# A change to a kernel

A Trainium2 kernel in raw Bass. Each change is traced through the code before it is run; then its result is given, and at the end why.

## The inputs

From the reference program:

~~~python
D_MODEL = 1024
BATCH = 1
SEQ = 256
DEPTH = 1
DEC_BATCH = 8
DEC_SEQ = 4
PAST_LEN = 2048
PAGE_SIZE = 128
D_MIX = D_MODEL
D_RET = D_MIX // 2
D_MOBA = D_MIX - D_RET
RET_HEADS = 4
RET_DK = D_RET // RET_HEADS
RET_DV = D_RET // RET_HEADS
RET_CHUNK = 128
MOBA_HEADS = 8
MOBA_HD = D_MOBA // MOBA_HEADS
MOBA_BLOCK = 256
MOBA_TOPK = 3
MOBA_Q_BLOCK = 64
N_EXPERTS = 32
TOP_K = 4
D_FF = D_MODEL
SWIGLU_LIMIT = 7.0
SWIGLU_ALPHA = 1.702
ROPE_BASE = 10000.0
EPS = 1e-5
D_IN = 4 * D_RET + 3 * D_MOBA
SPLIT_POINTS = (D_RET, 2 * D_RET, 3 * D_RET, 4 * D_RET, 4 * D_RET + D_MOBA, 4 * D_RET + 2 * D_MOBA)
NEG = -1e30
kernel_name = 'hymba_retention_moba_moe_step'
_drawn_inputs = setup_inputs
def setup_inputs(seed: int = 0) -> dict:
    key = jax.random.key(seed)
    ks = jax.random.split(key, 18)
    f32 = jnp.float32
    n_pages = PAST_LEN // PAGE_SIZE
    n_used = DEC_BATCH * n_pages
    n_phys = n_used + n_used // 4
    def nrm(k, shape, s):
        return jax.random.normal(k, shape, f32) * s
    return {
        'x_prompt': nrm(ks[0], (BATCH, SEQ, D_MODEL), 1.0),
        'x_sample': nrm(ks[1], (DEC_BATCH, DEC_SEQ, D_MODEL), 1.0),
        'cache_k': nrm(ks[2], (DEPTH, n_phys, PAGE_SIZE, MOBA_HEADS, MOBA_HD), 1.0),
        'cache_v': nrm(ks[3], (DEPTH, n_phys, PAGE_SIZE, MOBA_HEADS, MOBA_HD), 1.0),
        'state_ret': nrm(ks[4], (DEPTH, DEC_BATCH, RET_HEADS, RET_DK, RET_DV), 0.3),
        'page_table': jax.random.permutation(ks[5], n_phys)[:n_used].reshape(DEC_BATCH, n_pages).astype(jnp.int32),
        'norm1_g': 1.0 + nrm(ks[6], (DEPTH, D_MODEL), 0.02),
        'w_in': nrm(ks[7], (DEPTH, D_MODEL, D_IN), D_MODEL ** -0.5),
        'ret_norm_g': 1.0 + nrm(ks[8], (DEPTH, D_RET), 0.02),
        'w_out': nrm(ks[9], (DEPTH, D_MIX, D_MODEL), D_MIX ** -0.5),
        'norm2_g': 1.0 + nrm(ks[10], (DEPTH, D_MODEL), 0.02),
        'router_w': nrm(ks[11], (DEPTH, D_MODEL, N_EXPERTS), D_MODEL ** -0.5),
        'router_b': nrm(ks[12], (DEPTH, N_EXPERTS), 0.01),
        'w_gate_up': nrm(ks[13], (DEPTH, N_EXPERTS, D_MODEL, 2 * D_FF), D_MODEL ** -0.5),
        'b_gate_up': nrm(ks[14], (DEPTH, N_EXPERTS, 2 * D_FF), 0.01),
        'w_down': nrm(ks[15], (DEPTH, N_EXPERTS, D_FF, D_MODEL), D_FF ** -0.5),
        'b_down': nrm(ks[16], (DEPTH, N_EXPERTS, D_MODEL), 0.01),
        'final_norm_g': 1.0 + nrm(ks[17], (D_MODEL,), 0.02),
    }
def setup_inputs(seed=0):
    import zlib
    import numpy as np
    out = dict(_drawn_inputs(seed))
    spreads = {}
    factors = {'b_gate_up': 8.0, 'b_down': 8.0, 'final_norm_g': 2.853}
    for name, (base, spread) in spreads.items():
        noise = np.random.default_rng([zlib.crc32(name.encode()), seed]).standard_normal(out[name].shape)
        drawn = base * np.exp(spread * noise) if base else spread * noise
        out[name] = __import__('jax').numpy.asarray(drawn.astype(out[name].dtype))
    for name, factor in factors.items():
        out[name] = (out[name] * factor).astype(out[name].dtype)
    return out
~~~

## The kernel

This version passes the check below. Parts that the changes do not touch are left out, as marked.

~~~python
from contextlib import ExitStack
import numpy as np
import concourse.bass as bass
from concourse import mybir
F32 = mybir.dt.float32
I32 = mybir.dt.int32
U32 = mybir.dt.uint32
ALU = mybir.AluOpType
ACT = mybir.ActivationFunctionType
AXX = mybir.AxisListType.X
P = 128
D = 1024
KC = D // P
LP = 256
NS = 32
SEQS = 8
PAGES = 16
TILES = 3
TOK = LP + NS
COLS = (P, P, NS)
E = 32
F2 = 2048
SLOTS = 64
PAIRS = E // 2
ROUNDS = -(-TOK // SLOTS)
EXTRA = 18
BIG = 1.0e4
NEG = -1.0e30
EPS = 1e-5
RH = 4
MH = 8
SCALE = 64 ** -0.5
KSCALE = 128 ** -0.5
LIMIT = 7.0
ALPHA = 1.702
LOGITS = (4, 6, 4)
HEADS0 = (0, 2, 4, 6, 1, 3, 5, 7)
HEADS1 = (0, 2, 1, 3, 4, 6, 5, 7)
GAMMA = [1.0 - 2.0 ** (-5 - h) for h in range(RH)]
def shape_constants():
    parts = []
    def put(name, a):
        full = np.zeros((P, a.shape[1]), np.float32)
        full[: a.shape[0]] = a
        parts.append((name, full))
    put("ident", np.eye(P))
    put("eps", np.full((P, 1), EPS))
    half = 64
# ... lines 49 to 57 left out
    n = np.arange(P)
    rel = n[None, :] - n[:, None]
    decay = [np.where(rel >= 0, np.exp(np.maximum(rel, 0) * g), 0.0) * KSCALE for g in lg]
    put("decay", np.concatenate(decay, 1))
    seq, step = np.arange(NS) // 4, np.arange(NS) % 4
    same = seq[:, None] == seq[None, :]
    srel = step[None, :] - step[:, None]
    put("decay_s", np.concatenate(
        [np.where(same & (srel >= 0), np.exp(np.maximum(srel, 0) * g), 0.0) * KSCALE for g in lg], 1))
    qd = np.zeros((P, TILES * RH))
    kd = np.zeros((P, TILES * RH))
    for t in range(TILES):
        m, chunk = (n, P) if t < 2 else (step, 4)
        qd[: len(m), t * RH:(t + 1) * RH] = np.exp((m[:, None] + 1.0) * lg)
        kd[: len(m), t * RH:(t + 1) * RH] = np.exp((chunk - 1.0 - m[:, None]) * lg) * KSCALE
    put("q_dec", qd)
    put("k_dec", kd)
    put("causal", np.where(n[None, :] <= n[:, None], 0.0, NEG))
    own = np.full((P, 2, NS), NEG)
    for g in range(2):
        for r in range(P):
            s, i = 4 * g + r // 32, r % 4
            own[r, g, 4 * s:4 * s + i + 1] = 0.0
    put("own_mask", own.reshape(P, -1))
    put("seq_mask", (seq[:, None] == np.arange(SEQS)[None]) * 1.0)
    valid = np.ones((P, TILES))
    valid[NS:, 2] = 0.0
    put("before8", np.tile(np.tril(np.ones((8, 8)), -1).reshape(1, 64), (P, 1)))
    put("valid", valid)
    first_late = sum(a.shape[1] for _, a in parts)
    put("iota", np.tile(np.arange(ROUNDS * SLOTS, dtype=np.float32), (P, 1)))
    put("earlier", np.triu(np.ones((P, P)), 1))
    put("ones", np.ones((P, P)))
    table, at = {"late": (first_late, 0)}, 0
    for name, a in parts:
        table[name] = (at, a.shape[1])
        at += a.shape[1]
    return table, np.ascontiguousarray(np.concatenate([a for _, a in parts], 1))
class Ring:
    def __init__(self, banks, full, empty):
        self.banks, self.full, self.empty, self.n, self.base = banks, full, empty, 0, 0
    def bank(self):
        return self.banks[self.n % 2]
    def wait_empty(self, pe):
        if self.n >= 2:
            pe.wait_ge(self.empty, self.base + (self.n - 1))
    def filled(self, instruction):
        instruction.then_inc(self.full, 1)
        self.n += 1
        return self.n
    def wait_full(self, eng):
        eng.wait_ge(self.full, self.base + (self.n + 1))
    def emptied(self, instruction):
        instruction.then_inc(self.empty, 1)
        self.n += 1
        return self.n
    def loop(self, base):
        self.base = base
    def leave(self, passes, per_pass):
        self.base = 0
        self.n += (passes - 1) * per_pass
def build_kernel(nc, t, table, outs):
    with ExitStack() as ctx:
        def sem(name):
            return ctx.enter_context(nc.semaphore(name))
        ncols = table["late"][0]
        late_cols = sum(c for _, c in table.values()) - ncols
        WORDS = 53176
        arena = ctx.enter_context(nc.sbuf_tensor("arena", [P, WORDS], F32))
        psum = ctx.enter_context(nc.psum_tensor("psum", [P, 8, 512], F32))
        def at(start, *dims):
            flat = arena[:, start:start + int(np.prod(dims))]
            if len(dims) == 1:
                return flat
            names = "abcd"[:len(dims)]
            return flat.rearrange(f"p ({' '.join(names)}) -> p {' '.join(names)}",
                                  **dict(zip(names, dims)))
# ... lines 135 to 137 left out
        DN = 16384
# ... lines 139 to 147 left out
        k_dec = at(DN + 5376, TILES, RH, P)
# ... lines 149 to 151 left out
        consts = at(C0, ncols)
        def const(name):
            a, n = table[name]
            return consts[:, a:a + n]
# ... lines 156 to 165 left out
        KV = cur; cur += 8192
        kv = at(KV, 4, 4, 512)
        HT = cur; cur += 2304
        h_t = at(HT, KC, TOK)
        Z = cur; cur += 4608
        z = at(Z, 3, TILES, 512)
        mv_s = at(cur, 512); cur += 512
        SR = cur; cur += 4096
        s_raw = at(SR, 2, PAGES * P)
        Q = cur; cur += 3328
# ... lines 176 to 178 left out
        MX = cur; cur += 2304
# ... lines 180 to 193 left out
        v_blk = at(SR, SEQS, P)
# ... lines 195 to 225 left out
        before = at(Q + 1114, 2, 64)
# ... lines 227 to 234 left out
        def late_const(name):
            a, n = table[name]
            return late[:, a - ncols:a - ncols + n]
        iota, earlier, ones = late_const("iota"), late_const("earlier"), late_const("ones")
# ... lines 239 to 241 left out
        AHEAD = 2
# ... lines 243 to 255 left out
        BLOCKS = [4, 5, 6, 0, 1, 2, 3]
        SLOT = [0, 1, 2, 0, 1, 2, 0]
# ... lines 258 to 265 left out
        a_full, a_empty, d_full, d_empty = map(sem, ("a_full", "a_empty", "d_full", "d_empty"))
        act_step, dve_step, pool_step = map(sem, ("act_step", "dve_step", "pool_step"))
# ... lines 268 to 275 left out
        rot_done, kdec_ready, qdec_ready, vblk_ready = map(sem, (
            "rot_done", "kdec_ready", "qdec_ready", "vblk_ready"))
# ... lines 278 to 300 left out
        mark = {}
        block = ctx.enter_context(nc.Block())
        def wait_all(engine, marks):
            for semaphore, value in marks:
                engine.wait_ge(semaphore, value)
        def extra_pairs(engine):
            engine.wait_ge(over_ready, 1)
            return engine.value_load(n_over_i[0:1, 0:1], min_val=0, max_val=EXTRA)
        def load_pages(engine, seqs, done, cache, g, i, wait):
            pages = {}
            for s in seqs:
                row = page_sb[0:1, bass.ds(i * 4 + PAGES * (4 * g + s), 4)]
                pages[s] = nc.values_load_multi_w_load_instructions(
                    row, engines=[engine.engine], min_val=0, max_val=n_phys - 1)[1]
            for j in range(4):
                wait(j)
                for s in seqs:
                    engine.dma_start(kv[:, j, s, :], cache[bass.ds(pages[s][j], 1)].rearrange("a p n -> p (a n)"))\
                        .then_inc(done[j], 16)
        SP_SEQS, POOL_SEQS = (0, 1, 2), (3,)
        def k_pages(engine, seqs, done, g, i):
            load_pages(engine, seqs, done, ck, g, i, lambda j: engine.wait_ge(
                d_full, i * 8 + (mark["k_base"] + 32 * g + 2 * j - 6)))
        @block.tensor
        def _(pe):
            A = Ring((0, 1), a_full, a_empty)
            V = Ring((2, 3), d_full, d_empty)
            mm, tr = nc.tensor.matmul, nc.tensor.transpose
            def transposes(ring, blocks, rows=P):
                ring.wait_empty(pe)
                b = ring.bank()
                col = 0
                for src in blocks:
                    m = src.shape[1]
                    last = tr(psum[0:m, b, col:col + rows], src, ident[0:rows, 0:rows])
                    col += rows
                return ring.filled(last)
            def project(b, after_first=lambda: None):
                w = win[:, b % 3]
                pe.wait_ge(win_in[b % 3], 16 * (b // 3 + 1))
# ... lines 341 to 361 left out
            def evacuated(marks):
                for ring, n in marks:
                    pe.wait_ge(ring.empty, n)
            def z_transposes(slot, sample_ring, before=()):
                got = []
                for tile, ring in ((0, A), (1, V), (2, sample_ring)):
                    r = COLS[tile]
                    n = transposes(ring, [z[0:r, slot, tile, c * P:(c + 1) * P] for c in range(4)], r)
                    got.append((ring, n))
                return got
# ... lines 372 to 408 left out
                    def scores(j):
                        pe.wait_ge(a_empty, i * 8 + (a0 + 2 * j + 2))
                        pe.wait_ge(d_empty, i * 8 + (v0 + 2 * j + 2))
                        if j == 0:
                            pe.wait_ge(s_evac, i + (4 * g + 1))
                        for c in range(4):
                            for s in range(4):
                                last = mm(psum[NS * s:NS * (s + 1), 4, P * j:P * (j + 1)],
                                          q_blk[:, 4 * g + s, c, :], kt_sb[:, j % 2, s, c, :],
                                          start=c == 0, stop=c == 3)
                        last.then_inc(qk_done, 1)
# ... lines 420 to 430 left out
            def p_transposes(v):
                g, q = v // 4, v % 4
                pe.wait_ge(probs_ready, g + 1)
                n = transposes(A, [s_raw[:, g, (4 * q + j) * P:(4 * q + j + 1) * P] for j in range(4)])
                mark[f"pt{v}"] = (a_full, n)
                return n
            def own_transposes(g):
                pe.wait_ge(own_probs, g + 1)
                V.wait_empty(pe)
                return V.filled(tr(psum[0:NS, V.bank(), 0:P], own_s[:, g, :], ident))
            def values(v, n_pt, n_own=None):
                g, q = v // 4, v % 4
                pe.wait_ge(a_empty, n_pt)
                if q == 0:
                    pe.wait_ge(d_empty, n_own)
                    pe.wait_ge(mvs_ready, 1)
                    for s in range(4):
                        mm(psum[NS * s:NS * (s + 1), 6 + g, :], pt_own[0:NS, g, NS * s:NS * (s + 1)],
                           mv_s[0:NS, :], start=True, stop=False, skip_group_check=True)
                for j in range(4):
                    pe.wait_ge(kv_in[j], 48 * 8 + 64 * (v + 1))
                    for s in range(4):
                        last = mm(psum[NS * s:NS * (s + 1), 6 + g, :],
                                  pt_sb[:, v % 2, j * P + NS * s:j * P + NS * (s + 1)],
                                  kv[:, j, s, :], start=False, stop=q == 3 and j == 3,
                                  skip_group_check=True)
                    last.then_inc(v_used, 1)
            def o_transposes(g):
                pe.wait_ge(o_norm, g + 1)
                n = transposes(V, [o_sb[g][:, c * P:(c + 1) * P] for c in range(4)])
                mark[f"o_t{g}"] = (d_full, n)
# ... lines 462 to 516 left out
            rt.append((A, transposes(A, [q_dec[:, 0, c, :] for c in range(4)])))
            rt.append((V, transposes(V, [q_dec[0:NS, 1, c, :] for c in range(4)], NS)))
            mark["ret_t"] = [(A.full, A.n), (V.full, V.n)]
            pt = p_transposes(5)
            values(5, pt)
            evacuated(rt)
            sc = []
            for tile in range(3):
                w = COLS[tile]
                lo = tile * P
                V.wait_empty(pe)
                for h in range(RH):
                    last = mm(psum[0:w, V.bank(), h * w:(h + 1) * w], rk_t[:, h, lo:lo + w],
                              rq_t[:, h, lo:lo + w], start=True, stop=True)
                sc.append(V.filled(last))
            pe.wait_ge(kdec_ready, 1)
            evacuated(rv)
            for tile, ring in ((0, A), (1, V)):
                ring.wait_empty(pe)
                for h in range(RH):
                    last = mm(psum[:, ring.bank(), h * P:(h + 1) * P], k_dec[:, tile, h, :],
                              z[:, 2, tile, h * P:(h + 1) * P], start=True, stop=True)
                n = ring.filled(last)
                if tile == 0:
                    n_st1 = n
                    mark["st1"] = (a_empty, n)
            def output_part(tile, half, bank, chunks):
                for k in chunks:
                    last = mm(psum[:, bank, :], mix_t[:, k, tile * P:(tile + 1) * P],
                              win[:, (7 + half) % 3, k, :], start=k == 4, stop=k == 3,
                              skip_group_check=True)
                return last
            def output_sample(half):
                A.wait_empty(pe)
                for k in range(KC):
                    for j in range(4):
                        last = mm(psum[NS * j:NS * (j + 1), A.bank(), 0:P], mix_t[:, k, LP:TOK],
                                  win[:, (7 + half) % 3, k, j * P:(j + 1) * P],
                                  start=k == 0, stop=k == KC - 1)
                mark[f"w_out_s{half}"] = (a_empty, A.filled(last))
            def retention_output(tile):
                A.wait_empty(pe)
                for h in range(RH):
                    o = psum[:, A.bank(), h * P:(h + 1) * P]
                    last = mm(o, sc_p[:, tile, h, :], z[:, 2, tile, h * P:(h + 1) * P],
                              start=True, stop=tile == 0, skip_group_check=True)
                    if tile == 1:
                        last = mm(o, qd_t[:, h, :], st1[:, h, :], start=False, stop=True,
                                  skip_group_check=True)
                mark["ret_out"] = (a_empty, A.filled(last))
            def sample_retention_output():
                A.wait_empty(pe)
                o = [psum[NS * h:NS * (h + 1), A.bank(), 0:P] for h in range(RH)]
                for h in range(RH):
                    mm(o[h], sc_s[0:NS, h, :], z[0:NS, 2, 2, h * P:(h + 1) * P],
                       start=True, stop=False, skip_group_check=True)
                for s in range(SEQS):
                    for h in range(RH):
                        last = mm(o[h], qdm_flat[:, h, NS * s:NS * (s + 1)], state[:, s, h, :],
                                  start=False, stop=s == SEQS - 1, skip_group_check=True)
                A.filled(last)
            pe.wait_ge(d_empty, sc[2])
            pe.wait_ge(state_in, 16)
            sample_retention_output()
            def sample_state(h):
                pe.wait_ge(vblk_ready, h + 1)
                for half in range(2):
                    V.wait_empty(pe)
                    last = mm(psum[:, V.bank(), :], k_dec[0:NS, 2, h, :],
                              v_blk[0:NS, 4 * half:4 * half + 4, :], start=True, stop=True)
                    V.filled(last)
                mark[f"vblk{h}"] = (V.full, V.n)
            attention, retention = range(4, 8), range(4)
            pe.wait_ge(s_evac, 9)
            evacuated(prompt_mix)
            pe.wait_ge(win_in[1], 16 * 3)
            sample_state(0)
            pt = p_transposes(6)
            values(6, pt)
            sample_state(1)
            output_part(0, 0, 4, attention)
            pe.wait_ge(a_empty, n_st1)
            retention_output(0)
            retention_output(1)
            pe.wait_ge(own_ready, 1)
            output_part(1, 0, 5, attention)
            sample_state(2)
            pe.wait_ge(o_norm, 1)
            pe.wait_ge(win_in[2], 16 * 3)
            output_part(0, 1, 6, attention)
            sample_state(3)
            pt = p_transposes(7)
            values(7, pt)
            pe.wait_ge(ret_ready, 1)
            ret_mix = []
            for tile, ring in ((0, A), (1, V), (2, A)):
                r = COLS[tile]
                ret_mix.append((ring, transposes(ring, [tmp[0:r, tile, c, :] for c in range(4)], r)))
            mark["ret_mix"] = [(r.full, n) for r, n in ret_mix]
            o_transposes(1)
            def logits(tile):
                w = COLS[tile]
                for k in range(KC):
                    last = mm(psum[0:w, LOGITS[tile], E * tile:E * (tile + 1)], h2_t[:, k, tile * P:tile * P + w],
                              rw[:, k, :], start=k == 0, stop=k == KC - 1)
                return last
            def norm_transposes(tile):
                for ring, k0 in ((A, 0), (V, 4)):
                    transposes(ring, [hn[:, tile, k * P:(k + 1) * P] for k in range(k0, k0 + 4)])
# ... lines 626 to 651 left out
            def count(tile, lhs, src, **flags):
                return mm(psum[:, 5, E * tile:E * (tile + 1)], lhs, picked[:, src, :],
                          skip_group_check=True, **flags)
# ... lines 655 to 660 left out
            count(1, earlier, 1, start=False, stop=True)
            count(2, ones, 1, start=False, stop=True).then_inc(rank_full, 1)
            def gather(n):
                pe.wait_ge(sel_ready, n + 1)
                for k in range(KC):
                    for tile in range(3):
                        last = mm(psum[:, 6 + k // 4, P * (k % 4):P * (k % 4 + 1)],
                                  hn[:, tile, k * P:(k + 1) * P],
                                  sel[:, tile].rearrange("p a b -> p (a b)"),
                                  start=tile == 0, stop=tile == 2)
                last.then_inc(xt_full, 1)
            def combine(m):
                pe.wait_ge(sgt_ready, m + 1)
                pe.wait_ge(out_ready, m * 2 + 1)
                for u in range(6):
                    tile, half = u // 2, u % 2
                    if u >= 2:
                        pe.wait_ge(comb_added, m * 6 + (u - 1))
                    w = COLS[tile]
                    mm(psum[0:w, 3 + half, :], sgt[:, P * tile:P * tile + w],
                       out2[:, 512 * half:512 * (half + 1)], start=True, stop=True)\
                        .then_inc(comb_full, 1)
            def pair(n, ahead):
                pe.wait_ge(xt_ready, n + (1 if ahead else 2))
                pe.wait_ge(esel_ready, n + (1 if ahead else 2))
# ... lines 686 to 759 left out
        def _(act):
            A = Ring((0, 1), a_full, a_empty)
            chain = [0]
            def link(ins):
                chain[0] += 1
                ins.then_inc(act_step, 1)
                act.wait_ge(act_step, chain[0])
            def copy(out, in_, scale=1.0):
                return nc.scalar.activation(out, in_, ACT.Copy, scale=scale)
            def evacuate(out, rows=P, width=512):
                A.wait_full(act)
                A.emptied(copy(out, psum[0:rows, A.bank(), 0:width]))
            def evacuate_sample(out):
                A.wait_full(act)
                for j in range(4):
                    ins = copy(out[:, P * j:P * (j + 1)], psum[NS * j:NS * (j + 1), A.bank(), 0:P])
                A.emptied(ins)
            def evacuate_scaled(dst, w, tile, chunks, gains):
                A.wait_full(act)
                for n, k in enumerate(chunks):
                    ins = copy(dst[:, k, tile * P:tile * P + w],
                               psum[:, A.bank(), n * w:(n + 1) * w], scale=gains[:, k:k + 1])
                A.emptied(ins)
            def evacuate_t(dst, tile):
                w = COLS[tile]
                A.wait_full(act)
                A.emptied(copy(dst[:, 0:4, tile * P:tile * P + w],
                               psum[:, A.bank(), 0:4 * w].rearrange("p (c w) -> p c w", c=4)))
            act.wait_ge(zeroed, 1)
            act.wait_ge(consts_in, 16)
            def square(tile):
                r = COLS[tile]
                act.wait_ge(x_in[tile], 16)
                link(nc.scalar.activation(at(MX, D)[0:r], x_sb[0:r, tile, :], ACT.Square,
                                          accum_out=stat[0:r, tile:tile + 1]))
            def square_root(tiles):
                nc.scalar.activation(stat[:, 3 + tiles.start:3 + tiles.stop], stat[:, tiles], ACT.Sqrt,
                                     scale=1.0 / D, bias=const("eps")).then_inc(x_rms, 1)
            square(2)
            square_root(slice(2, 3))
# ... lines 800 to 810 left out
            def evacuate_block(slot):
                A.wait_full(act)
                A.emptied(copy(z[:, slot, 0, :], psum[:, A.bank(), :], scale=stat[:, 6:7]))
# ... lines 814 to 832 left out
            def probabilities(g):
                act.wait_ge(soft_bias, g + 1)
                for b in range(8):
                    s = s_raw[:, g, 256 * b:256 * (b + 1)]
                    ins = nc.scalar.activation(s, s, ACT.Exp, bias=sm[:, g, 24 + b:25 + b],
                                               scale=SCALE, accum_out=sm[:, g, 40 + b:41 + b])
                ins.then_inc(probs_ready, 1)
                nc.scalar.activation(own_s[:, g, :], own_s[:, g, :], ACT.Exp,
                                     bias=sm[:, g, 32:33], scale=SCALE,
                                     accum_out=sm[:, g, 48:49]).then_inc(own_probs, 1)
            def evacuate_pt(v):
                if v >= 2:
                    act.wait_ge(v_used, 4 * (v - 1))
                evacuate(pt_sb[:, v % 2, :])
# ... lines 847 to 883 left out
            act.wait_ge(qdec_ready, 1)
            act.wait_ge(kdec_ready, 1)
            evacuate_sample(ret_o[0:NS, 2].rearrange("p h d -> p (h d)"))
            evacuate_pt(6)
# ... lines 888 to 893 left out
            nc.scalar.activation(stat[:, 36:48], stat[:, 24:36], ACT.Sqrt, scale=1.0 / P,
                                 bias=const("eps")).then_inc(std_ready, 1)
            evacuate_pt(7)
            evacuate_scaled(mix_t, P, 0, range(4), gain[:, 16:20])
            evacuate_scaled(mix_t, NS, 2, range(4), gain[:, 16:20])
            def root(n, tile):
                act.wait_ge(y_ready, n + 1)
                link(nc.scalar.activation(squares, y[:, tile, :], ACT.Square,
                                          accum_out=stat[:, 9 + tile:10 + tile]))
                nc.scalar.activation(stat[:, 12 + tile:13 + tile], stat[:, 9 + tile:10 + tile], ACT.Sqrt,
                                     scale=1.0 / D, bias=const("eps")).then_inc(y_std, 1)
            def scaled(n, tile):
                act.wait_ge(y_rstd, n + 1)
                copy(hn[:, tile, :], y[:, tile, :], scale=stat[:, 15 + tile:16 + tile])\
                    .then_inc(hn_ready, 1)
# ... lines 909 to 922 left out
            def gathered(n):
                act.wait_ge(xt_full, n + 1)
                for k in range(KC):
                    ins = copy(xt[:, k, :], psum[:, 6 + k // 4, P * (k % 4):P * (k % 4 + 1)],
                               scale=gain[:, 8 + k:9 + k])
                ins.then_inc(xt_ready, 1)
            def pair(n, ahead):
                for e in range(2):
                    act.wait_ge(glu_ready, n * 2 + (e + 1))
# ... lines 932 to 954 left out
            for tile in range(3):
# ... lines 956 to 958 left out
                nc.scalar.activation(stat[:, 53 + tile:54 + tile], stat[:, 50 + tile:51 + tile], ACT.Sqrt,
                                     scale=1.0 / D, bias=const("eps")).then_inc(sq_ready, 1)
        @block.vector
        def _(dve):
            V = Ring((2, 3), d_full, d_empty)
            v = nc.vector
            chain = [0]
            def link(ins):
                chain[0] += 1
                ins.then_inc(dve_step, 1)
                dve.wait_ge(dve_step, chain[0])
            def evacuate(out, rows=P, width=512):
                V.wait_full(dve)
                V.emptied(v.tensor_copy(out, psum[0:rows, V.bank(), 0:width]))
            def evacuate_sample(out):
                V.wait_full(dve)
                for j in range(4):
                    ins = v.tensor_copy(out[:, P * j:P * (j + 1)], psum[NS * j:NS * (j + 1), V.bank(), 0:P])
                V.emptied(ins)
            def evacuate_scaled(dst, w, tile, chunks, gains):
                V.wait_full(dve)
                for n, k in enumerate(chunks):
                    ins = v.tensor_scalar(dst[:, k, tile * P:tile * P + w],
                                          psum[:, V.bank(), n * w:(n + 1) * w],
                                          gains[:, k:k + 1], None, ALU.mult)
                V.emptied(ins)
            def evacuate_t(dst, tile):
                w = COLS[tile]
                V.wait_full(dve)
                V.emptied(v.tensor_copy(dst[:, 0:4, tile * P:tile * P + w],
                                        psum[:, V.bank(), 0:4 * w].rearrange("p (c w) -> p c w", c=4)))
# ... lines 990 to 999 left out
            def evacuate_block(slot):
                V.wait_full(dve)
                V.emptied(v.tensor_scalar(z[:, slot, 1, :], psum[:, V.bank(), :], stat[:, 7:8], None,
                                          ALU.mult))
# ... lines 1004 to 1012 left out
            v.tensor_tensor(own_s.rearrange("p g t -> p (g t)"), psum[:, 5, 0:2 * NS],
                            const("own_mask"), ALU.add).then_inc(own_ready, 1)
            for g in range(2):
                with dve.Fori(0, 4) as i:
# ... lines 1017 to 1023 left out
            def choose(g):
# ... lines 1025 to 1043 left out
                link(v.tensor_scalar(w[:, 32:33], w[:, 33:34], -SCALE, None, ALU.mult))
                v.tensor_scalar(bias, bias, w[:, 32:33], None, ALU.add).then_inc(soft_bias, 1)
            def normalise(g):
                dve.wait_ge(own_probs, g + 1)
                w = sm[:, g, :]
                link(v.reduce_sum(w[:, 49:50], w[:, 40:49], axis=AXX))
                link(v.reciprocal(w[:, 50:51], w[:, 49:50]))
                dve.wait_ge(v_used, 16 * (g + 1))
                v.tensor_scalar(o_sb[g], psum[:, 6 + g, :], w[:, 50:51], None, ALU.mult).then_inc(o_norm, 1)
            def heads_to_mix(g):
                V.wait_full(dve)
                ps = psum[:, V.bank(), :].rearrange("p (c s h i) -> p c s h i", c=4, s=4, h=MH)
                for c in range(4):
                    for u in range(2):
                        dst = mix_t[64 * u:64 * (u + 1), 4 + c, LP + 16 * g:LP + 16 * (g + 1)]
                        ins = v.tensor_copy(dst.rearrange("p (s i) -> p s i", s=4),
                                            ps[64 * u:64 * (u + 1), c, :, 2 * c + u, :])
                V.emptied(ins)
            def evacuate_own(g):
                evacuate(pt_own[0:NS, g, :], rows=NS, width=P)
# ... lines 1064 to 1068 left out
            for u in range(6):
# ... lines 1070 to 1074 left out
                else:
# ... lines 1076 to 1079 left out
                    ins = v.tensor_tensor(dst[:, :, 1, :], src[:, :, 1, :],
                                          causal.unsqueeze(1).broadcast_to([P, 2, P]), ALU.add)
                n = V.emptied(ins)
            dve.wait_ge(d_empty, n)
            v.reduce_max(pm[:, 0:8], s_prompt[:, 0:8, :], axis=AXX)
            link(v.reduce_max(pm[:, 8:16], s_prompt[:, 8:24, :].rearrange("p (h b) t -> p h (b t)", h=8), axis=AXX))
            v.tensor_scalar(pm[:, 16:32], pm[:, 0:16], -SCALE, None, ALU.mult).then_inc(p_bias, 1)
            dve.wait_ge(mk_stored, 32)
            evacuate_block(1)
            dve.wait_ge(p_exp, 1)
            link(v.reciprocal(pm[:, 48:64], pm[:, 32:48]))
            v.tensor_tensor(s_prompt[:, 0:8, :], s_prompt[:, 0:8, :],
                            pm[:, 48:56].unsqueeze(2).broadcast_to([P, 8, P]), ALU.mult)
            s1 = s_prompt[:, 8:24, :].rearrange("p (h b) t -> p h (b t)", h=8)
            v.tensor_tensor(s1, s1, pm[:, 56:64].unsqueeze(2).broadcast_to([P, 8, LP]), ALU.mult)\
                .then_inc(p_probs, 1)
            for u in range(1, 6, 2):
                evacuate(pt_prompt[:, 4 * u:4 * u + 4, :].rearrange("p b t -> p (b t)"))
            V.wait_full(dve)
            V.emptied(v.tensor_copy(mix_t[:, 6:8, 0:LP],
                                    psum[:, V.bank(), :].rearrange("p (c w) -> p c w", c=2)))
            choose(1)
            dve.wait_ge(mv_stored, 32)
            dve.wait_ge(mvs_ready, 1)
            evacuate_block(2)
            evacuate_sample(z[0:NS, 2, 2, :])
            evacuate_own(1)
            dve.wait_ge(rot_done, 1)
            evacuate_block(0)
            normalise(0)
            heads_to_mix(0)
            evacuate_t(rq_t, 1)
            evacuate_t(rk_t, 1)
            evacuate_t(rk_t, 2)
            dve.wait_ge(qdm_zero, 1)
            V.wait_full(dve)
            V.emptied(v.tensor_copy(
                qdm[:, :, :, 0:4],
                psum[:, V.bank(), 0:P].rearrange("p (h s i) -> p h s i", h=RH, s=SEQS)))
            for tile in range(2):
                V.wait_full(dve)
                V.emptied(v.tensor_tensor(sc_p[:, tile].rearrange("p h t -> p (h t)"), psum[:, V.bank(), :],
                                          const("decay"), ALU.mult))
            V.wait_full(dve)
            V.emptied(v.tensor_tensor(sc_s[0:NS].rearrange("p h t -> p (h t)"), psum[0:NS, V.bank(), 0:P],
                                      const("decay_s")[0:NS], ALU.mult))
            V.wait_full(dve)
            dve.wait_ge(*mark["st1"])
            for h in range(RH):
                ins = v.scalar_tensor_tensor(st2[:, h, :], st1[:, h, :], GAMMA[h] ** P,
                                             psum[:, V.bank(), h * P:(h + 1) * P], ALU.mult, ALU.add)
            dve.wait_ge(d_empty, V.emptied(ins))
            dve.sem_inc(st2_ready, 1)
            def new_states(h):
                for half in range(2):
                    V.wait_full(dve)
                    s = state[:, 4 * half:4 * half + 4, h, :]
                    V.emptied(v.scalar_tensor_tensor(
                        s, s, GAMMA[h] ** 4, psum[:, V.bank(), :].rearrange("p (s d) -> p s d", s=4),
                        ALU.mult, ALU.add))
            dve.wait_ge(state_in, 16)
            new_states(0)
            new_states(1)
            ro, tm = (w.rearrange("p t h d -> p (t h) d") for w in (ret_o, tmp))
            dve.wait_ge(*mark["ret_out"])
            red = pm[:, 0:12]
            link(v.reduce_sum(red, ro, axis=AXX))
            link(v.tensor_scalar(red, red, 1.0 / P, None, ALU.mult))
            link(v.tensor_tensor(ro, ro, red.unsqueeze(2).broadcast_to([P, 12, P]), ALU.subtract))
            link(v.tensor_tensor(tm, ro, ro, ALU.mult))
            link(v.reduce_sum(stat[:, 24:36], tm, axis=AXX))
            dve.sem_inc(var_ready, 1)
            new_states(2)
            dve.wait_ge(sig_ready, 1)
            zg = z[:, 0].rearrange("p t (h d) -> p (t h) d", h=RH)
            sg = sig_g.rearrange("p t h d -> p (t h) d")
            link(v.tensor_tensor(sg, sg, zg, ALU.mult))
            link(v.tensor_tensor(ro, ro, sg, ALU.mult))
            dve.wait_ge(std_ready, 1)
            link(v.reciprocal(red, stat[:, 36:48]))
            v.tensor_tensor(tm, ro, red.unsqueeze(2).broadcast_to([P, 12, P]), ALU.mult)\
                .then_inc(ret_ready, 1)
            new_states(3)
            dve.wait_ge(d_empty, V.n)
            dve.sem_inc(state_new, 1)
            normalise(1)
            evacuate_scaled(mix_t, P, 1, range(4), gain[:, 16:20])
            heads_to_mix(1)
            dve.wait_ge(y_in, 32)
            lo, hi = slice(0, 512), slice(512, D)
            def inverse(n, tile):
                dve.wait_ge(y_std, n + 1)
                v.reciprocal(stat[:, 15 + tile:16 + tile], stat[:, 12 + tile:13 + tile]).then_inc(y_rstd, 1)
            dve.wait_ge(wo_full, 1)
            v.tensor_tensor(y[:, 0, lo], psum[:, 4, :], y[:, 0, lo], ALU.add)
            dve.wait_ge(wo_full, 2)
            v.tensor_tensor(y[:, 0, hi], psum[:, 6, :], y[:, 0, hi], ALU.add).then_inc(y_ready, 1)
            inverse(0, 0)
# ... lines 1178 to 1190 left out
            def one_hot(n, slots, first, gated):
                dst = selg if gated else sel
                wide = [P, TILES, 2, SLOTS]
                r = rankm[:, :, bass.ds(first, 2)].unsqueeze(3).broadcast_to(wide)
                i = slots.unsqueeze(1).unsqueeze(1).broadcast_to(wide)
                if not gated:
                    v.tensor_tensor(dst, i, r, ALU.is_equal).then_inc(sel_ready, 1)
                    return
                v.tensor_tensor(dst, i, r, ALU.is_equal).then_inc(selg_eq, 1)
                dve.wait_ge(selg_eq, n + 1)
                w = gates[:, :, bass.ds(first, 2)].unsqueeze(3).broadcast_to(wide)
                v.tensor_tensor(dst, dst, w, ALU.mult).then_inc(selg_ready, 1)
# ... lines 1203 to 1252 left out
            def choose_bias(first):
                v.tensor_copy(esel, ident[:, bass.ds(first, 2)].unsqueeze(2).broadcast_to([P, 2, SLOTS]))\
                    .then_inc(esel_ready, 1)
            def pair(n, ahead):
                for e in range(2):
                    m = n * 2 + e
                    dve.wait_ge(gu_used, n * 16 + 8 * (e + 1))
                    u = psum[:, 0:2, :].rearrange("p b (f two) -> p b f two", two=2)
                    two = lambda w: w.rearrange("p (b f) -> p b f", b=2)
                    v.tensor_scalar(two(g_sb), u[:, :, :, 0], LIMIT, None, ALU.min).then_inc(glu_ready, 1)
                    v.tensor_scalar(two(l_sb), u[:, :, :, 1], LIMIT, -LIMIT, ALU.min, ALU.max)\
                        .then_inc(u_read, 1)
# ... lines 1265 to 1275 left out
            def added(n, units=range(6)):
                for i in units:
                    tile, half = i // 2, i % 2
                    w = COLS[tile]
                    dve.wait_ge(comb_full, n * 6 + (i + 1))
                    dst = y[0:w, tile, 512 * half:512 * (half + 1)]
                    v.tensor_tensor(dst, psum[0:w, 3 + half, :], dst, ALU.add).then_inc(comb_added, 1)
            dve.wait_ge(gt_full, 1)
            v.tensor_copy(sgt[0:E, :], psum[0:E, 2, 0:TILES * P]).then_inc(sgt_ready, 1)
# ... lines 1285 to 1329 left out
            def final_norm(tile):
                w = COLS[tile]
                dve.wait_ge(sq_ready, tile + 1)
                r = stat[:, 53 + tile:54 + tile]
                v.reciprocal(r, r).then_inc(f_rstd, 1)
                dve.wait_ge(f_rstd, tile + 1)
                v.scalar_tensor_tensor(y_out[0:w, tile, :], y[0:w, tile, :], r[0:w], f_gain[0:w, :],
                                       ALU.mult, ALU.mult).then_inc(yo_ready, 1)
# ... lines 1338 to 1344 left out
        def _(pool):
            g_ = nc.gpsimd
            chain = [0]
            def link(ins):
                chain[0] += 1
                ins.then_inc(pool_step, 1)
                pool.wait_ge(pool_step, chain[0])
# ... lines 1352 to 1365 left out
            def store(prompt, sampled, slot, done):
                pool.dma_start(prompt[0, 0].rearrange("(t p) h d -> p t (h d)", p=P),
                               z[:, slot, 0:2, :]).then_inc(done, 16)
                pool.dma_start(sampled[0].rearrange("s i h d -> (s i) (h d)"),
                               z[0:NS, slot, 2, :]).then_inc(done, 16)
            wait_all(pool, mark["z1"])
            store(outs[2], outs[5], 1, mk_stored)
            wait_all(pool, mark["z2"])
            g_.tensor_copy(mv_s[0:NS, :], z[0:NS, 2, 2, :]).then_inc(mvs_ready, 1)
            store(outs[3], outs[6], 2, mv_stored)
            for i in range(1, 4):
                k_pages(pool, POOL_SEQS, kv_pool_in, 0, i)
            with pool.Fori(0, 4) as i:
                k_pages(pool, POOL_SEQS, kv_pool_in, 1, i)
            cos, sin = (const(n).rearrange("p (t f) -> p t f", t=TILES).unsqueeze(2)
                        .broadcast_to([P, TILES, RH, 64]) for n in ("cos", "sin"))
            pool.wait_ge(tables_in, 16)
            wait_all(pool, mark["prompt_o"])
            t1, t2 = tmp[:, :, :, 0:64], tmp[:, :, :, 64:128]
            for slot, dst, waits in ((0, rot_q, mark["z3"]), (1, rot_k, mark["z4"])):
                wait_all(pool, waits)
                src = z[:, slot].rearrange("p t (h d) -> p t h d", h=RH)
                x1, x2 = src[:, :, :, 0:64], src[:, :, :, 64:128]
                o1, o2 = dst[:, :, :, 0:64], dst[:, :, :, 64:128]
                g_.tensor_tensor(t1, x2, sin, ALU.mult)
                g_.tensor_tensor(o1, x1, cos, ALU.mult)
                g_.tensor_tensor(t2, x1, sin, ALU.mult)
                link(g_.tensor_tensor(o2, x2, cos, ALU.mult))
                g_.tensor_tensor(o1, o1, t1, ALU.subtract)
                link(g_.tensor_tensor(o2, o2, t2, ALU.add))
                pool.sem_inc(rot_done, 1)
            qd = const("q_dec").rearrange("p (t h) -> p t h", t=TILES)
            kd = const("k_dec").rearrange("p (t h) -> p t h", t=TILES)
            g_.tensor_tensor(q_dec, rot_q[:, 1:3], qd[:, 1:3].unsqueeze(3).broadcast_to([P, 2, RH, P]),
                             ALU.mult).then_inc(qdec_ready, 1)
            g_.tensor_tensor(k_dec, rot_k, kd.unsqueeze(3).broadcast_to([P, TILES, RH, P]),
                             ALU.mult).then_inc(kdec_ready, 1)
            pool.wait_ge(*mark["block6"])
            link(g_.memset(qdm_flat.rearrange("p a b -> p (a b)"), 0.0))
            pool.sem_inc(qdm_zero, 1)
            pool.wait_ge(*mark["pt3"])
            wait_all(pool, mark["z5"])
            for h in range(RH):
                if h:
                    pool.wait_ge(*mark[f"vblk{h - 1}"])
                g_.tensor_tensor(v_blk[0:NS],
                                 z[0:NS, 2, 2, h * P:(h + 1) * P].unsqueeze(1).broadcast_to([NS, SEQS, P]),
                                 const("seq_mask")[0:NS].unsqueeze(2).broadcast_to([NS, SEQS, P]),
                                 ALU.mult).then_inc(vblk_ready, 1)
            pool.wait_ge(st2_ready, 1)
            pool.dma_start(outs[4][0, 0].rearrange("h k v -> k h v"), st2).then_inc(st2_stored, 16)
            pool.wait_ge(state_new, 1)
            pool.dma_start(outs[7][0].rearrange("s h k v -> k (s h) v"),
                           state.rearrange("p s h v -> p (s h) v")).then_inc(state_stored, 16)
            pool.wait_ge(*mark["pt7"])
            link(g_.memset(y[:, 2, :], 0.0))
            pool.sem_inc(y_zero, 1)
            wait_all(pool, mark["ret_mix"])
            link(g_.memset(lg.rearrange("p a b -> p (a b)"), 0.0))
            g_.memset(bgu, 0.0)
            g_.memset(sgt, 0.0)
            link(g_.memset(out2, 0.0))
            pool.sem_inc(moe_zero, 1)
            pool.wait_ge(*mark["w_out"])
            g_.memset(rankm.rearrange("p a b -> p (a b)"), BIG)
            link(g_.memset(gates.rearrange("p a b -> p (a b)"), 0.0))
            pool.sem_inc(moe_zero, 1)
        @block.sync
        def _(sp):
# ... lines 1435 to 1442 left out
            def load_block(b):
                if b >= 3:
                    sp.wait_ge(*mark[f"block{b - 3}"])
                src = w_in[:, :, 512 * BLOCKS[b]:512 * (BLOCKS[b] + 1)] if b < 7 else \
                    w_out[:, :, 512 * (b - 7):512 * (b - 6)]
                sp.dma_start(win[:, b % 3], src).then_inc(win_in[b % 3], 16)
# ... lines 1449 to 1463 left out
                def wait(j, v=v):
                    if v == 0:
                        sp.wait_ge(d_full, mark["k_base"] + 64 + 2 * j - 6)
                    else:
                        sp.wait_ge(v_used, 4 * (v - 1) + j + 1)
# ... lines 1469 to 1479 left out
            def load_gu(e, k, one=0):
                src = w_gu[e] if isinstance(e, int) else w_gu[bass.ds(e, 1)].rearrange("a d f -> (a d) f")
                src = src[P * k:P * (k + 1), :]
                if one and k < AHEAD:
                    sp.dma_start(gu_odd[k], src).then_inc(gu_odd_in[k], 16)
                else:
                    sp.dma_start(gu[:, k, :], src).then_inc(gu_in[k], 16)
            def load_dn(e, q):
                src = w_dn[e] if isinstance(e, int) else w_dn[bass.ds(e, 1)].rearrange("a d f -> (a d) f")
                sp.dma_start(dn[:, 2 * q:2 * q + 2, :],
                             src[2 * P * q:2 * P * (q + 1), :].rearrange("(m p) n -> p m n", p=P))\
                    .then_inc(dn_in[q], 16)
# ... lines 1492 to 1517 left out
            def load_gate_up(e, n, one, chunks):
                for k in chunks:
                    sp.wait_ge(gu_used, n * 16 + (8 * one + k - (15 if k < AHEAD else 7)))
                    load_gu(e, k, one)
            def load_down(e, n, one):
                for q in range(4):
                    sp.wait_ge(dn_used, n * 8 + (4 * one + q - 3))
                    load_dn(e, q)
# ... lines 1526 to 1532 left out
            def load_pair(e, n, following):
                load_gate_up(e, n, 0, others)
                load_gate_up(e + 1, n, 1, first)
                load_down(e, n, 0)
                load_gate_up(e + 1, n, 1, others)
                if following:
                    load_gate_up(e + 2, n + 1, 0, first)
                load_down(e + 1, n, 1)
# ... lines 1541 to 1563 left out
_INS = ["x_prompt", "x_sample", "cache_k", "cache_v", "state_ret", "page_table", "norm1_g", "w_in",
        "ret_norm_g", "w_out", "norm2_g", "router_w", "router_b", "w_gate_up", "b_gate_up",
        "w_down", "b_down", "final_norm_g"]
_OUTS = [(1, 256, 1024), (8, 4, 1024), (1, 1, 256, 8, 64), (1, 1, 256, 8, 64), (1, 1, 4, 128, 128),
         (1, 8, 4, 8, 64), (1, 8, 4, 8, 64), (1, 8, 4, 128, 128)]
def kernel(**inputs):
# ... lines 1570 to 1574 left out
    tensors = {name: nc.dram_tensor(name, a.shape, mybir.dt.from_np(a.dtype), kind="ExternalInput").ap()
               for name, a in arrays.items()}
    outs = [nc.dram_tensor(f"out_{i}", shape, F32, kind="ExternalOutput").ap()
# ... lines 1578 to 1582 left out
~~~

## The check

Each version is built for the chip and then run in the instruction-level simulator with its race detector on. The run must end, and the outputs must be finite and agree with the reference within bounds. A version can fail by a data race, a semaphore race, a deadlock, NaN or inf, wrong values, a read of memory that it has not written, or a refusal by the build. The simulator fills memory that was never written with NaN and refuses most reads of bytes that still belong to an earlier tile. The race detector takes semaphore waits and drains, with what follows from them, as order. Queue order serves between TensorE's matmuls and transposes, except in the row-tile case below; on another engine it does not order a compute instruction's write after an earlier compute instruction's read, whatever the distance. It also counts as data races, when nothing orders them, two engines on one PSUM bank and 32-partition quadrant, reads included; two matmuls from different row tiles of one tiling mode into one bank and quadrant; and two Pool instructions in which different Q7 cores both read or both write the same 16 partitions, the cores being counted from each operand's start partition. A wait on an engine's compute instruction covers its earlier compute instructions. Most reads of SBUF or PSUM bytes last written under another tensor's name are refused, padding included.

## Change 1, to the kernel above

~~~diff
--- before.py
+++ after.py
@@ -79,7 +79,7 @@
             s, i = 4 * g + r // 32, r % 4
             own[r, g, 4 * s:4 * s + i + 1] = 0.0
     put("own_mask", own.reshape(P, -1))
-    put("seq_mask", (seq[:, None] == np.arange(SEQS)[None]) * 1.0)
+    put("seq_mask", np.tile((seq[:, None] == np.arange(SEQS)[None]) * 1.0, (2, 1)))
     valid = np.ones((P, TILES))
     valid[NS:, 2] = 0.0
     put("before8", np.tile(np.tril(np.ones((8, 8)), -1).reshape(1, 64), (P, 1)))
@@ -529,7 +529,7 @@
                     last = mm(psum[0:w, V.bank(), h * w:(h + 1) * w], rk_t[:, h, lo:lo + w],
                               rq_t[:, h, lo:lo + w], start=True, stop=True)
                 sc.append(V.filled(last))
-            pe.wait_ge(kdec_ready, 1)
+            pe.wait_ge(kdec_ready, 2)
             evacuated(rv)
             for tile, ring in ((0, A), (1, V)):
                 ring.wait_empty(pe)
@@ -578,33 +578,33 @@
             pe.wait_ge(d_empty, sc[2])
             pe.wait_ge(state_in, 16)
             sample_retention_output()
-            def sample_state(h):
-                pe.wait_ge(vblk_ready, h + 1)
-                for half in range(2):
+            def sample_states(pair, half):
+                pe.wait_ge(vblk_ready, pair + 1)
+                for u in range(2):
+                    r = slice(NS * u, NS * (u + 1))
                     V.wait_empty(pe)
-                    last = mm(psum[:, V.bank(), :], k_dec[0:NS, 2, h, :],
-                              v_blk[0:NS, 4 * half:4 * half + 4, :], start=True, stop=True)
-                    V.filled(last)
-                mark[f"vblk{h}"] = (V.full, V.n)
+                    V.filled(mm(psum[:, V.bank(), :], k_dec[r, 2, 2 * pair + u, :],
+                                v_blk[r, 4 * half:4 * half + 4, :], start=True, stop=True))
+                mark[f"vblk{pair}"] = (V.full, V.n)
             attention, retention = range(4, 8), range(4)
             pe.wait_ge(s_evac, 9)
             evacuated(prompt_mix)
             pe.wait_ge(win_in[1], 16 * 3)
-            sample_state(0)
+            sample_states(0, 0)
             pt = p_transposes(6)
             values(6, pt)
-            sample_state(1)
+            sample_states(0, 1)
             output_part(0, 0, 4, attention)
             pe.wait_ge(a_empty, n_st1)
             retention_output(0)
             retention_output(1)
             pe.wait_ge(own_ready, 1)
             output_part(1, 0, 5, attention)
-            sample_state(2)
+            sample_states(1, 0)
             pe.wait_ge(o_norm, 1)
             pe.wait_ge(win_in[2], 16 * 3)
             output_part(0, 1, 6, attention)
-            sample_state(3)
+            sample_states(1, 1)
             pt = p_transposes(7)
             values(7, pt)
             pe.wait_ge(ret_ready, 1)
@@ -1102,7 +1102,12 @@
             dve.wait_ge(mv_stored, 32)
             dve.wait_ge(mvs_ready, 1)
             evacuate_block(2)
-            evacuate_sample(z[0:NS, 2, 2, :])
+            V.wait_full(dve)
+            for j in range(4):
+                if j % 2:
+                    v.tensor_copy(z[NS:2 * NS, 2, 2, P * j:P * (j + 1)], psum[NS * j:NS * (j + 1), V.bank(), 0:P])
+                ins = v.tensor_copy(z[0:NS, 2, 2, P * j:P * (j + 1)], psum[NS * j:NS * (j + 1), V.bank(), 0:P])
+            V.emptied(ins)
             evacuate_own(1)
             dve.wait_ge(rot_done, 1)
             evacuate_block(0)
@@ -1130,16 +1135,16 @@
                                              psum[:, V.bank(), h * P:(h + 1) * P], ALU.mult, ALU.add)
             dve.wait_ge(d_empty, V.emptied(ins))
             dve.sem_inc(st2_ready, 1)
-            def new_states(h):
-                for half in range(2):
+            def new_states(pair, half):
+                for h in (2 * pair, 2 * pair + 1):
                     V.wait_full(dve)
                     s = state[:, 4 * half:4 * half + 4, h, :]
                     V.emptied(v.scalar_tensor_tensor(
                         s, s, GAMMA[h] ** 4, psum[:, V.bank(), :].rearrange("p (s d) -> p s d", s=4),
                         ALU.mult, ALU.add))
             dve.wait_ge(state_in, 16)
-            new_states(0)
-            new_states(1)
+            new_states(0, 0)
+            new_states(0, 1)
             ro, tm = (w.rearrange("p t h d -> p (t h) d") for w in (ret_o, tmp))
             dve.wait_ge(*mark["ret_out"])
             red = pm[:, 0:12]
@@ -1149,7 +1154,7 @@
             link(v.tensor_tensor(tm, ro, ro, ALU.mult))
             link(v.reduce_sum(stat[:, 24:36], tm, axis=AXX))
             dve.sem_inc(var_ready, 1)
-            new_states(2)
+            new_states(1, 0)
             dve.wait_ge(sig_ready, 1)
             zg = z[:, 0].rearrange("p t (h d) -> p (t h) d", h=RH)
             sg = sig_g.rearrange("p t h d -> p (t h) d")
@@ -1159,7 +1164,7 @@
             link(v.reciprocal(red, stat[:, 36:48]))
             v.tensor_tensor(tm, ro, red.unsqueeze(2).broadcast_to([P, 12, P]), ALU.mult)\
                 .then_inc(ret_ready, 1)
-            new_states(3)
+            new_states(1, 1)
             dve.wait_ge(d_empty, V.n)
             dve.sem_inc(state_new, 1)
             normalise(1)
@@ -1400,18 +1405,24 @@
                              ALU.mult).then_inc(qdec_ready, 1)
             g_.tensor_tensor(k_dec, rot_k, kd.unsqueeze(3).broadcast_to([P, TILES, RH, P]),
                              ALU.mult).then_inc(kdec_ready, 1)
+            pool.wait_ge(kdec_ready, 1)
+            link(g_.tensor_copy(k_dec[NS:2 * NS, 2, 1::2, :], k_dec[0:NS, 2, 1::2, :]))
+            pool.sem_inc(kdec_ready, 1)
             pool.wait_ge(*mark["block6"])
             link(g_.memset(qdm_flat.rearrange("p a b -> p (a b)"), 0.0))
             pool.sem_inc(qdm_zero, 1)
             pool.wait_ge(*mark["pt3"])
             wait_all(pool, mark["z5"])
             for h in range(RH):
-                if h:
-                    pool.wait_ge(*mark[f"vblk{h - 1}"])
-                g_.tensor_tensor(v_blk[0:NS],
-                                 z[0:NS, 2, 2, h * P:(h + 1) * P].unsqueeze(1).broadcast_to([NS, SEQS, P]),
-                                 const("seq_mask")[0:NS].unsqueeze(2).broadcast_to([NS, SEQS, P]),
-                                 ALU.mult).then_inc(vblk_ready, 1)
+                r = slice(NS * (h % 2), NS * (h % 2) + NS)
+                if h == 2:
+                    pool.wait_ge(*mark["vblk0"])
+                ins = g_.tensor_tensor(v_blk[r], z[r, 2, 2, h * P:(h + 1) * P].unsqueeze(1).broadcast_to([NS, SEQS, P]),
+                                       const("seq_mask")[r].unsqueeze(2).broadcast_to([NS, SEQS, P]),
+                                       ALU.mult)
+                link(ins)
+                if h % 2:
+                    pool.sem_inc(vblk_ready, 1)
             pool.wait_ge(st2_ready, 1)
             pool.dma_start(outs[4][0, 0].rearrange("h k v -> k h v"), st2).then_inc(st2_stored, 16)
             pool.wait_ge(state_new, 1)
~~~

### Trace

1. Hunks in order.
- `seq_mask` becomes [64, 8]: partitions 32-63 repeat 0-31, width unchanged.
- TensorE waits `kdec_ready` 2 instead of 1.
- `sample_states(pair, half)`: two matmuls per call on ring V (banks 2, 3), operands on partitions 0-31 then 32-63; marks `vblk0`, `vblk1`.
- Calls become (0,0), (0,1), (1,0), (1,1).
- VectorE inlines `evacuate_sample`, adding copies of heads 1, 3 to `z[32:64, 2, 2]`.
- `new_states(pair, half)` and its four calls.
- Pool adds a wait, a copy `k_dec[0:32]` to `k_dec[32:64]` for odd heads, and a second `kdec_ready` increment.
- Pool `v_blk` loop: halves by `h % 2`, `link` on each, `vblk_ready` once a pair, one wait on `vblk0`.

2. Does `seq_mask` shift the table? `put` fills `full[: a.shape[0]]`, with 8 columns as before. Offsets stay. Row 32+r equals row r, matching the token copied to partition 32+r.

3. `kdec_ready` counts. The multiply gives 1. Pool waits for 1, copies, links, then `sem_inc` gives 2. The second increment follows the first through `pool.wait_ge(kdec_ready, 1)`. ScalarE keeps `act.wait_ge(kdec_ready, 1)`; is that ambiguous? The value climbs 0, 1, 2 in a fixed order, so reaching 1 always means the multiply completed. ScalarE then writes `ret_o[0:NS, 2]` after `A.wait_full`, a fill that TensorE issues after its wait for 2. No ambiguity arises.

4. The Pool copy. Source `k_dec[0:32, 2, 1::2, :]`, destination `k_dec[32:64, 2, 1::2, :]`, both [32, 2, 128] fp32 in SBUF, start partitions 0 and 32.
- Read after write and write after write against the multiply over all 128 partitions: `pool.wait_ge(kdec_ready, 1)` closes both.
- Counted from the operand's start, cores 0 and 1 write partitions 32-63, which cores 2 and 3 wrote in the multiply. The check counts this as a race only if unordered; the same wait orders it.
- Next neighbour: `link` waits for the copy before the `qdm_flat` memset.
- TensorE reads these bytes in `sample_states`, after waiting for 2.
- Legality: the partition comes from dim 0 on both sides and the later step is 256 elements. The Trainium skill does not say whether a Pool copy may have different start partitions. The check's wording on cores counted from each operand's start treats such operands as runnable. This stays a residual doubt, not a finding.

5. Deadlock through the later increment? The copy needs only the multiply. TensorE already waited for the multiply at that point. The copy stands before `mark["block6"]`, so no new cycle forms.

6. VectorE copies. j=0: PSUM 0-31 to z 0-31. j=1: PSUM 32-63 to `z[32:64, ..., 128:256]`, then to `z[0:32]`. j=3: PSUM 96-127 to `z[32:64, ..., 384:512]`, then to `z[0:32]`. The last instruction carries `V.emptied`, one increment as before, so ring counts hold, and a wait on it covers the earlier copies. Pool waits on `mark["z5"]`, set in left-out lines. The old loop read the `z[0:NS, 2, 2]` bytes under that wait, and only these ring increments signal them, so the mark must reach this increment or a later one.

7. Who else touches `z[32:64, 2, 2]`? The stores and `mv_s` copy use `z[0:NS, slot, 2]` and tiles 0:2. The Pool rotation reads slots 0 and 1; `zg` is slot 0. `sample_retention_output` reads `z[0:NS, 2, 2]`. `z_transposes` takes `0:r` with r=32 for tile 2. An early zeroing is signalled by `zeroed`, its lines left out. No printed access conflicts. Heads 1 and 3 are exactly the columns Pool reads at r=32:64, so no unwritten bytes are read from z.

8. Pool `v_blk` loop.
- h=0: writes `v_blk[0:32]`, links.
- h=1: writes `v_blk[32:64]`, links, `vblk_ready` = 1.
- h=2: waits `vblk0`, rewrites 0:32.
- h=3: rewrites 32:64, `vblk_ready` = 2.
All operands of one instruction share a start partition. Core aliasing: h=1 has cores 0, 1 on partitions 32-63, and every instruction is linked, so neighbours are ordered.

9. Is the rewrite ordered after both reads of pair 0? `mark["vblk0"]` is set in (0,0) and overwritten in (0,1). Which value does Pool see? The TensorE body is written before the Pool body, and Pool reads marks such as `pt7` that TensorE sets later, so TensorE is traced in full first. Pool gets `(d_full, V.n)` after the fourth fill. That covers all four matmuls reading pair 0. h=3 follows the same wait. Closed.

10. `v_blk` aliases `s_raw[:, 0, 0:1024]`. Partitions 32-63 are newly written. Earlier users include ScalarE's `probabilities(0)` and the transposes v=0..3. `pool.wait_ge(*mark["pt3"])` follows transposes over all 128 partitions, which followed `probs_ready`. Closed. After h=3 the next Pool access near there is the `y[:, 2, :]` memset behind `state_new` and `pt7`; `state_new` follows the last evacuation.

11. Row tiles. u=0 uses row tile 0, u=1 row tile 32; the output covers 128 partitions of a bank. Let n be even at (0,0) for illustration: u=0 bank 2, u=1 bank 3. They differ. (0,1): u=0 bank 2 again, after `wait_empty` on the evacuation of the fill two back. Every refill of a bank passes that semaphore, whatever parity results. Other row-tile-0 matmuls nearby go to banks 4, 5, 6 (`output_part`), 6, 7 (`values`), 0, 1 (ring A). No shared bank lacks order. `lhsT` and `rhs` both start at 32, as the Trainium skill, "TensorE: Matmul & The Clock Gate", requires of a row position.

12. Ring pairing. TensorE fills: (h0,half0), (h1,half0), (h0,half1), (h1,half1), (h2,half0), (h3,half0), (h2,half1), (h3,half1). VectorE: `new_states(0,0)` gives h0, h1 at half 0, and so on in the same order. Eight fills, eight evacuations, at unchanged positions. `GAMMA[h]` matches. Values: partitions 32-63 hold head h of `k_dec` already scaled by `kd` rows 0-31, and masked v of head h.

13. Is `state` updated after its readers? `sample_retention_output` precedes all fills on TensorE, and VectorE waits on those fills, which covers earlier matmuls. Slices updated are disjoint.

14. Deadlock on `vblk_ready`. (0,0) needs h=0, 1, which need `pt3`, `z5`, as before. (1,0) needs 2; Pool needs `vblk0`, reached at (0,1), whose `wait_empty` needs `new_states(0,0)`, which precedes `ret_out` on VectorE. (1,0) u=0, 1 need `new_states(0,1)`, also before `ret_out`. The chain runs forward.

15. Weighing. No certain fault follows from the printed lines. The riskiest new access is the partition-shifted Pool copy into `k_dec[32:64]`, closed by `pool.wait_ge(kdec_ready, 1)` and `link`; its acceptance by the build is the remaining doubt. Next comes the `v_blk` rewrite, closed by `pool.wait_ge(*mark["vblk0"])`. The version is expected to pass.

Verdict before the run: it passes the check (chance of passing: 72 in 100).

### Result

The version passed the check.

## Why change 1 passed

A near version failed with a data race:

~~~text
RaceCondition: Serialization hazard (Pool instruction with Q7 core 0 writing SBUF partitions 32-47 then Pool instruction with Q7 core 2 writing SBUF partitions 32-47): the earlier instruction is Pool instruction #68 and engine Pool is only synchronized with Pool instructions through #67 when the current instruction issues; two Q7 cores both reading, or both writing, the same 16 SBUF partitions at the same time can corrupt data and hang the Pool engine (seen on trn2 hardware). Make the Pool engine wait for the earlier instruction's completion before it issues the current one.
Earlier instruction:
[cut]
~~~

From that version to this one:

~~~diff
--- before.py
+++ after.py
@@ -1407,5 +1407,6 @@
                              ALU.mult).then_inc(kdec_ready, 1)
             pool.wait_ge(kdec_ready, 1)
-            g_.tensor_copy(k_dec[NS:2 * NS, 2, 1::2, :], k_dec[0:NS, 2, 1::2, :]).then_inc(kdec_ready, 1)
+            link(g_.tensor_copy(k_dec[NS:2 * NS, 2, 1::2, :], k_dec[0:NS, 2, 1::2, :]))
+            pool.sem_inc(kdec_ready, 1)
             pool.wait_ge(*mark["block6"])
             link(g_.memset(qdm_flat.rearrange("p a b -> p (a b)"), 0.0))
~~~

The weakest place is the added Pool copy from `k_dec[0:NS, 2, 1::2, :]` to `k_dec[NS:2 * NS, 2, 1::2, :]`. The deciding rule comes from the message and the check's text: two Pool instructions in which different Q7 cores write the same 16 partitions need a wait for completion or an explicit drain between them, the cores being counted from each operand's start partition. The copy's destination starts at 32, so core 0 writes partitions 32-47. An instruction whose operand starts at 0 puts core 2 there.

Toward the `k_dec` multiply, `pool.wait_ge(kdec_ready, 1)` gives the order; both versions have it. The near version ended the copy with `.then_inc(kdec_ready, 1)`, which orders TensorE but never makes Pool itself wait for the copy. The message names core 0 then core 2 on partitions 32-47, with Pool synchronized only through #67: #68 is the copy, the only printed Pool write starting at partition 32 that the near version leaves unlinked. The current instruction is the `qdm_flat` memset (its shape is left out), the next Pool compute instruction and itself linked, although it writes other bytes. Evidently `mark["block6"]` does not follow from the copy. `link(...)` makes Pool wait on `pool_step` for the copy before the memset issues, and `pool.sem_inc(kdec_ready, 1)` keeps the count at 2. The hazard is real on trn2; a chip run of either version is not run.

The trace in hindsight. The forecast was right. Step 4 decided it: it counted cores from the operand's start and noted that `link` waits for the copy before the `qdm_flat` memset, the line the near version lacked. Step 15 ranked that copy riskiest. One detail of step 10 is false: `v_blk` covers `s_raw[:, 0, 0:1024]`, which among the transposes only v=0 and v=1 read, not v=0..3; the wait on `mark["pt3"]` covers them all the same. Step 10 also places `y[:, 2, :]` near `v_blk`, although its address is left out. The pass settles, for the build and simulator only, step 4's doubt about a Pool copy with different start partitions. Step 6 inferred `mark["z5"]` from left-out lines, step 7 left `zeroed` unseen, and step 9 inferred that TensorE's body is traced before Pool's; the pass agrees with all three.

To carry over. When a change adds a Pool compute instruction whose operand starts at another partition than its neighbours' operands, and it and a neighbour both read or both write the same 16 partitions, check that a Pool wait for completion or a drain stands both before and after it, even where the neighbours touch other bytes. An increment that only another engine waits on does not hold back the next Pool instruction, unless a Pool wait before that instruction follows from it.
